# Transformer block: modulated projections, convolution, gated recurrence, attention, mixture of experts

A Trainium2 kernel in Tile, and a series of changes to it. Each change is traced through the code, then its result is given.

The head phase sums squares of the 16 `xT` tiles, derives `rstd`, computes the modulation rows on TensorE and starts six input units, with weights split into F32R high and low parts so that three matmuls form one product. The input phase then runs one weight quarter per `tick`, and `beside_in` places convolution taps, modulation sums, recurrence and attention stages beside it. The output phase does the same for `w_out`, closes the `work` pool at `i == 11` and opens new pools, after which a routed expert stage and a final norm follow. PSUM is two tags of four banks each, `mm` mainly for the projections and `bg`, which also takes start units 4 and 5, for most other work. Tile orders reads and writes by data dependency and gives each tile its slot at its first write.

## The inputs

The reference program's inputs, by name, type and shape:

~~~text
x: float32 [1, 512, 2048]
c: float32 [1, 2048]
ctx: float32 [1, 256, 2048]
c_ctx: float32 [2048]
w_ada: float32 [1, 2048, 12288]
b_ada: float32 [1, 12288]
g_mix: float32 [1, 2048]
g_ffn: float32 [1, 2048]
w_in: float32 [1, 2048, 6656]
conv_w: float32 [1, 31, 512]
conv_b: float32 [1, 512]
conv_ln_g: float32 [1, 512]
conv_ln_b: float32 [1, 512]
na_rpb: float32 [1, 16, 15, 31]
hgrn_lb: float32 [1, 2, 512]
hgrn_norm_g: float32 [1, 512]
w_out: float32 [1, 2048, 2048]
w_router_group: float32 [1, 2048, 4]
b_router_group: float32 [1, 4]
w_router_expert: float32 [1, 2048, 32]
b_router_expert: float32 [1, 32]
w_exp_gate: float32 [1, 32, 2048, 512]
w_exp_up: float32 [1, 32, 2048, 512]
w_exp_down: float32 [1, 32, 512, 2048]
g_final: float32 [2048]
~~~

## The kernel

This version passes the check below. Parts that the changes do not touch are left out, as marked.

~~~python
from collections import deque
from contextlib import ExitStack
import concourse.bass as bass
import concourse.tile as tile
from concourse import mybir
from concourse._compat import with_exitstack
F32 = mybir.dt.float32
F32R = mybir.dt.float32r
BF16 = mybir.dt.bfloat16
U8 = mybir.dt.uint8
AF = mybir.ActivationFunctionType
ALU = mybir.AluOpType
AX = mybir.AxisListType
PSUM = bass.MemoryType.PSUM
P = 128
D = 2048
KT = D // P
T = 512
L = 256
S = T + L
ROWS = 8
CK = 31
HC = 4
NHEAD = 16
NE = 32
NL = 4 + NE
CAP = 64
EPS = 1e-6
RUN = 265
AHEAD = 20
NSTART = 6
LEAD = 2
SUMS = (3, 6, 9)
BUDGET, ATTN, MOST = 0.7, 1.0, 3
NW = 6
SPLITS = {0: (4,), 1: (5,), 2: (6, 7), 4: (8,), 5: (9,), 6: (10, 11), 8: (12,), 9: (13,), 10: (14,), 11: (15,)}
STEPS = (0, 3, 3, 2, 2, 1, 1, 1, 1, 1, 1, 0, 0)
FIRST = (6, 4, 4, 2)
BOTH = ("k", "v", "zf", "zb", "i")
HEAD = ("zf", "zb", "i", "hq", "g")
MIX_ORDER = [0, 1, 2, 3, 12, 13, 14, 15, 4, 5, 6, 7, 8, 9, 10, 11]
@with_exitstack
def hybrid_block_kernel(ctx: ExitStack, tc: tile.TileContext, I, out):
# ... lines 44 to 46 left out
    const = ctx.enter_context(tc.tile_pool(name="const", bufs=1))
    psum = ctx.enter_context(tc.tile_pool(name="psum", bufs=4, space=PSUM))
    def mmbank(name):
        return psum.tile([P, 512], F32, name=name, tag="mm")
    def bank(name):
        return psum.tile([P, 512], F32, name=name, tag="bg")
    s_work, s_x = (ctx.enter_context(ExitStack()) for _ in range(2))
    slab = ctx.enter_context(tc.tile_pool(name="slab", bufs=1))
    work = s_work.enter_context(tc.tile_pool(name="work", bufs=1))
    xpool = s_x.enter_context(tc.tile_pool(name="xpool", bufs=1, side="right"))
    vec = work.tile([P, I["vec"].shape[1]], F32, name="vec")
    nc.sync.dma_start(vec, I["vec"])
    cf = const.tile([P, 256], F32, name="cf")
    nc.sync.dma_start(cf, I["cf"])
    onesc = work.tile([P, P], F32, name="onesc")
    nc.gpsimd.memset(onesc, 1.0 / 512)
    ident = cf[:, 0:128]
    ones = cf[:, 128:256]
    c_in = vec[:, 0:32].rearrange("p (k t) -> p k t", t=2)
    b_ada = vec[:, 32:128]
    g_mix = vec[:, 128:144]
    g_ffn = vec[:, 144:160]
# ... lines 69 to 73 left out
    sel = vec[:, 300:302]
    strips = vec[:, 302:306]
    sc = work.tile([P, KT, 2], F32, name="sc")
    nc.scalar.activation(sc, c_in, AF.Silu)
    mods = const.tile([P, 6, KT, 2], F32, name="mods")
    warm = const.tile([P, 1], F32, name="warm")
    def table(f):
        nc.scalar.activation(warm, ones[:, 0:1], f)
    table(AF.Ln)
    def rsqrt_newton(dst, v, r):
        nc.vector.scalar_tensor_tensor(v, v, -0.5, r, op0=ALU.mult, op1=ALU.mult)
        nc.vector.tensor_mul(v, v, r)
        nc.vector.scalar_tensor_tensor(dst, v, 1.5, r, op0=ALU.add, op1=ALU.mult)
    def t2(name, dtype=F32, shape=None):
        return work.tile(shape or [P, 512], dtype, name=name, tag="t2", bufs=27)
    def t1(name, dtype=F32, shape=None):
        return work.tile(shape or [P, 256], dtype, name=name, tag="t1", bufs=7)
    def raw(name, shape=None):
        return slab.tile(shape or [P, 512], F32, name=name, tag="raw", bufs=6)
    def small(name, w=1):
        return work.tile([P, w], F32, name=name, tag=f"s{w}", bufs=8)
    def split_tiles(n):
        return [slab.tile([P, n], F32R, name=name, tag=name, bufs=2) for name in ("wh", "wl")]
    def split(w, n=512, scale=None):
        wh, wl = split_tiles(n)
        if scale:
            nc.scalar.mul(wh, w, scale)
            nc.vector.scalar_tensor_tensor(wl, w, scale, wh.bitcast(F32), op0=ALU.mult, op1=ALU.subtract)
        else:
            nc.scalar.copy(wh, w)
            nc.vector.tensor_sub(wl, w, wh.bitcast(F32))
        return wh, wl
    cs = work.tile([P, KT, 32], F32, name="cs", tag="bias", bufs=2)
    nc.gpsimd.memset(cs, 0.0)
    nc.vector.tensor_copy(cs[:, :, 0:2], sc)
    xs = []
    for k in range(KT):
        x_t = t2(f"x{k}")
        nc.sync.dma_start(x_t, I["xT"][k])
        xs.append(x_t)
    seq = deque()
    for k in range(KT):
        seq += [("ada", k, q) for q in range(8)] + [("st", k, q) for q in range(2)]
    here = {}
    def head_load():
        n, k, q = seq.popleft()
        if n == "st":
            w = raw("w_st")
            nc.sync.dma_start(w[:, 0:384], I["w_st"][k, q])
        else:
            if q == 1:
                w = raw("w_ada")
            elif q in (0, 4):
                w = work.tile([P, 512], F32, name="w_ada", tag="kx", bufs=4)
            else:
                w = t2("w_ada")
            nc.sync.dma_start(w, I["w_ada1"][k, :, 2 * q:2 * q + 2])
        here[n, k, q] = w
    def head_get(*key):
        while seq and (len(here) < AHEAD or key not in here):
            head_load()
        return here.pop(key)
    ss = bank("ss")
    for k in range(KT):
        sq = t2("sq")
        nc.scalar.activation(sq, xs[k], AF.Square)
        if k % 4 == 0:
            acc0 = sq
        else:
            nc.vector.tensor_add(acc0, acc0, sq)
        if k % 4 == 3:
            nc.tensor.matmul(ss, ones, acc0, start=k == 3, stop=k == KT - 1)
    xh = xpool.tile([P, KT, S], F32R, name="xh")
    xl = xpool.tile([P, KT, S], F32R, name="xl")
    def head_mm(k, q, acc):
        w = head_get("ada", k, q)
        for i in range(2):
            kt = 2 * q + i
            g = kt % 4
            nc.tensor.matmul(acc[32 * g:32 * g + 32, 0:256], cs[:, kt, :], w[:, 256 * i:256 * i + 256],
                             start=kt < 4, stop=kt >= KT - 4, tile_position=(0, 32 * g))
    def head_mods(k, a_s):
        pm = bank("pm")
        nc.tensor.matmul(pm[:, 0:2], a_s[:, 0:128], sel, start=True, stop=True)
        nc.tensor.matmul(pm[:, 2:4], a_s[:, 128:256], sel, start=True, stop=True)
        t = small("m2", 2)
        nc.vector.tensor_scalar(t, pm[:, 0:2], b_ada[:, 16 + k:17 + k], 1.0, op0=ALU.add, op1=ALU.add)
        nc.vector.tensor_scalar(mods[:, 1, k, :], pm[:, 2:4], b_ada[:, k:k + 1], None, op0=ALU.add)
        nc.vector.tensor_scalar(mods[:, 0, k, :], t, g_mix[:, k:k + 1], None, op0=ALU.mult)
    def modulated(k):
        x_t, a, b = xs[k], mods[:, 0, k, 0:1], mods[:, 1, k, 0:1]
        nc.scalar.activation(xh[:, k, 0:T], x_t, AF.Identity, bias=b, scale=a)
        nc.vector.tensor_scalar(x_t, x_t, a, b, op0=ALU.mult, op1=ALU.add)
        nc.vector.tensor_sub(xl[:, k, 0:T], x_t, xh[:, k, 0:T].bitcast(F32))
    def product(po, h, l, mh_, ml_, first, last):
        nc.tensor.matmul(po, h, mh_, start=first, stop=False)
        nc.tensor.matmul(po, h, ml_, start=False, stop=False)
        nc.tensor.matmul(po, l, mh_, start=False, stop=last)
    ps0 = {}
    wst = {}
    def start_product(k, u):
        if k == 0:
            ps0[u] = (mmbank if u < 4 else bank)(f"p_start{u}")
        wh, wl = wst[k, u // 3]
        sl = slice(128 * (u % 3), 128 * (u % 3) + 128)
        product(ps0[u], wh[:, sl], wl[:, sl], xh[:, k, 0:T], xl[:, k, 0:T], k == 0, k == KT - 1)
    def run(q, n):
        for _ in range(min(n, len(q))):
            q.popleft()()
    v0, rstd = t2("v0"), t2("rstd")
    nc.vector.tensor_scalar(v0, ss, 1.0 / D, EPS, op0=ALU.mult, op1=ALU.add)
    r0 = t2("r0")
    nc.scalar.activation(r0, v0, AF.Ln)
    nc.scalar.activation(r0, r0, AF.Exp, scale=-0.5)
    rsqrt_newton(rstd, v0, r0)
    def head_rows(k):
        acc = bank("acc")
        for q in range(8):
            head_mm(k, q, acc)
        a_s = t1("a_s")
        nc.scalar.copy(a_s, acc[:, 0:256])
        return a_s
    def head_tile(k):
        nc.vector.tensor_mul(xs[k], xs[k], rstd)
        for half in range(2):
            wst[k, half] = split(head_get("st", k, half)[:, 0:384], 384)
    a_s = head_rows(0)
    head_tile(0)
    for k in range(KT):
        head_mods(k, a_s)
        modulated(k)
        if k + 1 < KT:
            a_s = head_rows(k + 1)
        for u in range(NSTART):
            start_product(k, u)
        if k + 1 < KT:
            head_tile(k + 1)
    def context():
        acc = None
        for j, x_t in enumerate(xcs):
            sq = t2("sq", shape=[P, 2, L])
            nc.scalar.activation(sq, x_t, AF.Square)
            if j:
                nc.gpsimd.tensor_tensor(acc, acc, sq, op=ALU.add)
            else:
                acc = sq
            if j % 4 == 3:
                yield 0.1
        yield 0.1
        yield 0.0
        ssc = bank("ssc")
        for j in range(2):
            nc.tensor.matmul(ssc[:, 0:L], ones, acc[:, j], start=j == 0, stop=j == 1)
        v, r = t1("v1"), t1("r1")
        nc.vector.tensor_scalar(v, ssc[:, 0:L], 1.0 / D, EPS, op0=ALU.mult, op1=ALU.add)
        yield 0.3
        nc.scalar.activation(r, v, AF.Ln)
        nc.scalar.activation(r, r, AF.Exp, scale=-0.5)
        yield 0.1
        rsqrt_newton(r, v, r)
        yield 1.0
        rows = r[:, None, :].to_broadcast([P, 2, L])
        for j in range(LEAD + 8):
            if j < 8:
                nc.gpsimd.tensor_tensor(xcs[j], xcs[j], rows, op=ALU.mult)
            j -= LEAD
            if j < 0:
                continue
            for i in range(2):
                k, x_t = 2 * j + i, xcs[j][:, i]
                nc.scalar.activation(x_t, x_t, AF.Identity, bias=mods[:, 1, k, 1:2], scale=mods[:, 0, k, 1:2])
            h, l = (t[:, 2 * j:2 * j + 2, T:S] for t in (xh, xl))
            nc.scalar.copy(h, xcs[j])
            nc.gpsimd.tensor_tensor(l, xcs[j], h.bitcast(F32), op=ALU.subtract)
            yield 0.0
    cmask = work.tile([P, 3, 256], BF16, name="cmask")
    lmask = work.tile([P, 8, P], U8, name="lmask")
    for v in range(3):
        m = t1("cm")
        nc.sync.dma_start(m, I["cmask"][:, v])
        nc.gpsimd.tensor_copy(cmask[:, v], m)
    for v in range(0, 8, 4):
        m = t2("lm", shape=[P, 4, P])
        nc.sync.dma_start(m, I["lmask"][:, v:v + 4])
        nc.gpsimd.tensor_copy(lmask[:, v:v + 4], m)
    mix = {}
    taps = deque()
    stages = deque()
    mod_ops = deque()
    def step(n=1):
        cost, rest = 0.0, []
        for _ in range(n):
            while stages:
                try:
                    y = next(stages[0])
                    cost += y if isinstance(y, float) else 0.2
                    if callable(y):
                        cost += 0.8
                        rest.append(y)
                    break
                except StopIteration:
                    stages.popleft()
        return cost, rest
    def rest_of_mods():
        loads = deque()
        def load(j, kt):
            w = raw("w_ada2")
            nc.sync.dma_start(w, I["w_ada2"][j, :, kt])
            loads.append(w)
        seq = [(j, kt) for j in range(16) for kt in range(KT)]
        ahead = iter(seq)
        accs = {}
        def one(j, kt):
            nxt = next(ahead, None)
            if nxt:
                load(*nxt)
            if kt == 0:
                accs[j] = t2("m_acc")
                nc.vector.tensor_scalar(accs[j], loads.popleft(), sc[:, kt, 0:1], None, op0=ALU.mult)
            else:
                nc.vector.scalar_tensor_tensor(accs[j], loads.popleft(), sc[:, kt, 0:1], accs[j],
                                               op0=ALU.mult, op1=ALU.add)
        def total(j):
            a = accs.pop(j)
            sums = bank("sums")
            for i in range(4):
                nc.tensor.matmul(sums[32 * i:32 * i + 32, 0:128], ones[:, 0:32], a[:, cc(i)], start=True, stop=True,
                                 tile_position=(0, 32 * i))
            rows = t1("rows", shape=[P, 128])
            nc.scalar.copy(rows, sums[:, 0:128])
            yield
            pm = bank("pm")
            nc.tensor.matmul(pm[:, 0:4], rows, strips, start=True, stop=True)
            yield
            which, k0 = j // 4, 4 * (j % 4)
            m = mods[:, 2 + which, k0:k0 + 4, 0]
            nc.vector.tensor_tensor(m, pm[:, 0:4], b_ada[:, 32 + 16 * which + k0:36 + 16 * which + k0], op=ALU.add)
            if which == 2:
                nc.vector.tensor_scalar(m, m, 1.0, None, op0=ALU.add)
                nc.vector.tensor_mul(m, m, g_ffn[:, k0:k0 + 4])
        def first():
            load(*next(ahead))
            load(*next(ahead))
        mod_ops.append(first)
        sums = None
        for j, kt in seq:
            mod_ops.append(lambda j=j, kt=kt: one(j, kt))
            if j and kt in SUMS:
                mod_ops.append(sums)
            if kt == KT - 1:
                sums = lambda g=total(j): next(g, None)
        mod_ops.extend([sums] * 3)
    def conv_in(j, pa_, pg):
        hp = t2("hp")
        nc.scalar.activation(hp, pg, AF.Sigmoid)
        nc.vector.tensor_mul(hp, pa_, hp)
        mix[j] = t2(f"mix{j}")
        def tap(k):
            d = k - CK // 2
            if d == 0:
                nc.vector.tensor_scalar(mix[j], hp, conv_w[:, j, k:k + 1], conv_b[:, j:j + 1], op0=ALU.mult, op1=ALU.add)
                return
            o, i = slice(max(0, -d), T - max(0, d)), slice(max(0, d), T - max(0, -d))
            nc.vector.scalar_tensor_tensor(mix[j][:, o], hp[:, i], conv_w[:, j, k:k + 1], mix[j][:, o],
                                           op0=ALU.mult, op1=ALU.add)
        for k in [CK // 2] + [k for k in range(CK) if k != CK // 2]:
            taps.append(lambda k=k: tap(k))
    def conv_norm(calm):
        tot = t2("ctot")
        for j in range(3):
            nc.gpsimd.tensor_tensor(tot, mix[j + 1], tot if j else mix[0], op=ALU.add)
        yield
        yield
        mu = bank("mu")
        nc.tensor.matmul(mu, onesc, tot, start=True, stop=True)
        yield
        sqs = []
        for j in range(4):
            nc.vector.tensor_tensor(mix[j], mix[j], mu, op=ALU.subtract)
            sqs.append(t2("csq"))
            nc.scalar.activation(sqs[j], mix[j], AF.Square)
            yield
        for j in range(3):
# ... lines 357 to 359 left out
        var = bank("var")
        nc.tensor.matmul(var, onesc, sqs[0], start=True, stop=True)
        yield
        v, r = t2("rs_v"), t2("rs_r")
# ... lines 364 to 370 left out
        for j in range(4):
            nc.gpsimd.tensor_tensor(mix[j], mix[j], r, op=ALU.mult)
            yield
        while not calm():
            yield
        for j in range(4):
            nc.scalar.activation(mix[j], mix[j], AF.Silu, bias=ln_b[:, j:j + 1], scale=ln_g[:, j:j + 1])
    def chunks(t):
        return t.rearrange("p (c t) -> p c t", t=P)
    def cc(c):
        return slice(128 * c, 128 * c + 128)
    def gate_of(pz, pzc):
        f, fc, k, kc = t2("f"), t1("fc"), t2("k"), t1("kc")
        nc.scalar.activation(f, pz, AF.Sigmoid)
        nc.scalar.activation(k, pz, AF.Sigmoid, scale=-1.0)
        nc.scalar.activation(fc, pzc[:, 0:L], AF.Sigmoid)
        nc.scalar.activation(kc, pzc[:, 0:L], AF.Sigmoid, scale=-1.0)
        return f, fc, k, kc
    def context_key(d, fc, kc):
        w = t1("wc")
        a, b = (w[:, L - 2::-1], fc[:, L - 1:0:-1]) if d == 0 else (w[:, 1:L], fc[:, 0:L - 1])
        e = L - 1 if d == 0 else 0
        nc.gpsimd.memset(w[:, e:e + 1], 1.0)
        nc.vector.tensor_tensor_scan(a, b, b, 1.0, op0=ALU.mult, op1=ALU.min)
        nc.vector.tensor_mul(w, w, kc)
        return w
    def gate_in(d, pz, pzc):
        f, fc, k, kc = gate_of(pz, pzc)
        return f, k, context_key(d, fc, kc)
    def copy_in(ps):
        v, vc = t2("iv"), t1("ivc")
        nc.scalar.copy(v, ps[0])
        nc.scalar.copy(vc, ps[1][:, 0:L])
        return v, vc
    def silu_in(pz, name):
        r = t2(name)
        nc.scalar.activation(r, pz, AF.Silu)
        return r
    def hgrn(h, z, vals, q, g):
# ... lines 410 to 414 left out
        A = t2("A")
        X, lv = {}, {}
        def end(d, m):
            return m - 1 if d == 0 else 0
# ... lines 419 to 434 left out
            def rest():
                for d in range(2):
                    n, f, e = near[d], 1 - near[d], end(d, m)
                    nc.vector.tensor_mul(v4(pp[d])[:, :, n], v4(pp[d])[:, :, n],
                                         v4(pp[d])[:, :, f, e:e + 1].to_broadcast(shp))
            return rest
        def products(b, keys, queries, other=0):
            for c in range(4):
                for j in range(2):
                    s_, t_ = 128 * c + 64 * j, 128 * c + 64 * (j ^ other)
                    nc.tensor.matmul(b[64 * j:64 * j + 64, t_:t_ + 64], keys[:, s_:s_ + 64], queries[:, t_:t_ + 64],
                                     start=True, stop=True, tile_position=(0, 64 * j))
        def quarter(t, j, i):
            return t[64 * j:64 * j + 64, :, 64 * i:64 * i + 64]
        def take(b, l):
            for j in range(2):
                if l == 6:
                    nc.scalar.copy(quarter(chunks(A), j, 1 - j), quarter(chunks(b), j, 1 - j))
                    continue
                mk = quarter(lmask, j, j)[:, l:l + 1].to_broadcast([64, 4, 64])
                to, new = quarter(chunks(A), j, j), quarter(chunks(b), j, j)
                if l == 0:
                    nc.vector.tensor_tensor(to, new, mk, op=ALU.mult)
                else:
                    nc.vector.copy_predicated(to, mk, new)
        def level_mm(l):
            b = lv[l] = bank("lv")
            products(b, *X.pop(l), l == 6)
        def level_take(l):
            take(lv.pop(l), l)
# ... lines 465 to 509 left out
        S_ = []
        for d in range(2):
            S_.append(work.tile([P, P], F32, name="S0", tag="st", bufs=4))
# ... lines 513 to 515 left out
        for n in range(4):
# ... lines 517 to 524 left out
            if n < 3:
                for d in range(2):
                    c = order[d][n]
                    s1 = work.tile([P, P], F32, name="S1", tag="st", bufs=4)
# ... lines 529 to 552 left out
    def by_unit(t):
        return t.rearrange("p (r u c) -> p u r c", r=ROWS, c=8)
    def units(t):
        return t.rearrange("p (u r c) -> p u r c", r=ROWS, c=8)
    def bias_of(h):
# ... lines 558 to 563 left out
        B = work.tile([P, 4, 256], F32, name="bias", tag="bias", bufs=2)
# ... lines 565 to 569 left out
        return B
    def pair_of(t, first, second, n=256):
        return bass.AP(tensor=t.tensor, offset=t.offset + first, ap=[list(t.ap[0]), [second - first, 2], [1, n]])
    HALF = (slice(0, 64), slice(64, 128))
    def keys_in(ps):
        kx = [work.tile([P, S], F32R, name="kx", tag="kx", bufs=4) for _ in range(2)]
# ... lines 576 to 585 left out
    def values_in(ps):
        t, c = t2("vT"), t1("vC")
        nc.scalar.copy(units(t), by_unit(ps[0]))
        nc.scalar.copy(c, ps[1][:, 0:L])
        return t, c
    def queries_in(ps):
        qx = [t2(f"qx{h}", F32R) for h in range(2)]
        ql = t2("ql", F32R)
        for h, hs in enumerate(HALF):
            nc.scalar.copy(units(qx[h][hs]), by_unit(ps[0][hs]))
            nc.gpsimd.dma_start(qx[h][HALF[1 - h]], qx[h][hs])
            nc.vector.tensor_tensor(units(ql[hs]), by_unit(ps[0][hs]), units(qx[h][hs].bitcast(F32)), op=ALU.subtract)
        return qx, ql
    def attention(p, kx, vv, qq):
        vT, vC = vv
        b = [bank(f"vt{i}") for i in range(3)]
        srcs = [vT[:, 64 * u:64 * u + 128] for u in range(7)] + [vC[:, 0:128], vC[:, 128:256]]
        for i, s_ in enumerate(srcs):
            nc.tensor.transpose(b[i // 4][:, cc(i % 4)], s_, ident)
        bias = [bias_of(2 * p + h) for h in range(2)]
        yield
        va_, vb_, vx = t2("va"), t2("vb"), t1("vx", shape=[P, 128])
        nc.vector.tensor_copy(va_, b[0])
        nc.scalar.copy(vb_, b[1])
        nc.vector.tensor_copy(vx, b[2][:, 0:128])
        vtile = [(va_, vb_, vx)[i // 4][:, cc(i % 4)] for i in range(9)]
        while "q" not in qq:
            yield
        yield
        qx, ql = qq["q"]
        o = None
        U0 = (0, 1, 3, 4)
        sS, sums, ptS = {}, {}, {}
        for n in range(7):
            j = n - 3
            if j >= 0:
                if o is None:
                    o = bank("o")
                for t in range(4):
                    vt = vtile[U0[j] + 2 * t] if t < 2 else vtile[5 + t]
                    for h, hs in enumerate(HALF):
                        nc.tensor.matmul(o[hs, cc(j)], vt[:, hs], ptS[j, h][:, cc(t)], start=t == 0, stop=t == 3,
                                         tile_position=(0, 64 * h))
            j = n - 1
            if 0 <= j < 4:
                for h in range(2):
                    rs = small("rs")
                    nc.vector.reciprocal(rs, sums[j, h])
                    nc.scalar.mul(sS[j, h], sS[j, h], rs)
            if n < 4:
                for h, hs in enumerate(HALF):
                    s_ps = bank("sc")
                    u = 64 * U0[n]
                    nc.tensor.matmul(s_ps, qx[h][:, cc(n)], pair_of(kx[h], u, T), start=True, stop=False)
                    nc.tensor.matmul(s_ps, ql[hs, cc(n)], pair_of(kx[h][hs], u, T), start=False, stop=True)
                    s_ = sS[n, h] = t2("s")
                    nm, sm = small("nm"), small("sm")
                    v = (0, 1, 1, 2)[n]
                    nc.vector.tensor_tensor_reduce(s_.rearrange("p (a b) -> p a b", a=2),
                                                   s_ps.rearrange("p (a b) -> p a b", a=2),
                                                   pair_of(bias[h], 256 * v, 768), -1.0, 3.0e38,
                                                   op0=ALU.add, op1=ALU.min, accum_out=nm)
                    nc.scalar.activation(s_, s_, AF.Exp, bias=nm, scale=-1.0, accum_out=sm)
                    sums[n, h] = sm
            j = n - 2
            if 0 <= j < 4:
                for h in range(2):
# ... lines 653 to 656 left out
                    if h:
                        nc.scalar.copy(x, pt)
                    else:
                        nc.vector.tensor_copy(x, pt)
            yield ATTN
        mix[4 + p] = t2(f"mix{4 + p}")
        nc.vector.tensor_copy(by_unit(mix[4 + p]), units(o))
        yield
    order = unit_order()
    jobs = deque()
    got = {}
    count = {"conv": 0, "h": 0, "p": 0}
    def finish(n, ps):
        if n == "a":
            got["a"] = ps[0]
        elif n == "gate":
            conv_in(count["conv"], got["a"], ps[0])
            count["conv"] += 1
        elif n in ("zf", "zb"):
            got[n] = gate_in(int(n == "zb"), *ps)
        elif n == "i":
            got[n] = copy_in(ps)
        elif n in ("hq", "g"):
# ... lines 680 to 693 left out
    def add_tick(load, mm, scale=None):
        ticks.append((load, mm, scale))
# ... lines 696 to 700 left out
            def load(w, q=q):
                nc.sync.dma_start(w, I["w_in"][u - NSTART, :, 4 * q:4 * q + 4])
# ... lines 703 to 721 left out
    TWO = (slice(0, NL), slice(64, 64 + NL))
    waiting = deque()
    def out_tile(dt, po):
        xt = ob["xt"].pop(dt)
# ... lines 726 to 734 left out
        waiting.append((dt, xt))
        while waiting and (dt % 2 or dt == KT - 2):
            k, x_ = waiting.popleft()
            sl = TWO[k % 2]
            nc.tensor.matmul(pl["log"][sl], ob["wrs"][:, k], x_, start=k < 2, stop=k >= KT - 2,
                             tile_position=(0, sl.start))
        if dt == KT - 1:
            rows = pt.rearrange("p (t d) -> p t d", t=4)
            sqs = [ob["pool"].tile([P, P], F32, name="sq", tag="sq", bufs=4) for _ in range(4)]
# ... lines 744 to 754 left out
        for t in range(4):
            sq = ob["pool"].tile([P, P], F32, name="sq", tag="sq", bufs=4)
# ... lines 757 to 761 left out
    for dts in [range(4)] + [range(dt, dt + 1) for dt in range(4, KT - 4)] + [range(KT - 4, KT)]:
        for q in range(4):
            for dt in dts:
                def load(w, dt=dt, q=q):
                    nc.sync.dma_start(w, I["w_out"][dt, :, 4 * q:4 * q + 4])
                def mm(wh, wl, dt=dt, q=q):
                    if q == 0:
                        banks[dt] = mmbank("po")
                    po = banks[dt]
                    for i in range(4):
                        m = MIX_ORDER[4 * q + i]
                        product(po, wh[:, cc(i)], wl[:, cc(i)], mh[m], ml[m], q == 0 and i == 0, q == 3 and i == 3)
                    if q == 3:
                        jobs.append(lambda: stages.append(out_tile(dt, po)))
                add_tick(load, mm)
    loaded, parts = deque(), deque()
    pending = deque()
    def refill(n):
        while len(loaded) < n and pending:
            w = raw("w")
            pending.popleft()(w)
            loaded.append(w)
    def tick(beside):
        refill(3)
        if not parts:
            parts.append(split(loaded.popleft(), scale=ticks[0][2]))
            refill(3)
        load, mm, _ = ticks.popleft()
        if loaded:
            nxt = loaded.popleft()
            later = lambda: parts.append(split(nxt, scale=ticks[0][2]))
        else:
            later = lambda: None
        wh, wl = parts.popleft()
        later()
        n = len(jobs)
        mm(wh, wl)
        beside(n)
    for l, _, _ in ticks:
        pending.append(l)
    refill(3)
    parts.append(split(loaded.popleft()))
    xcs = []
    for k in range(0, KT, 2):
        xcs.append(t2(f"xc{k}", shape=[P, 2, L]))
        nc.sync.dma_start(xcs[-1], I["cT"][:, k:k + 2])
    for u in range(NSTART):
        finish(order[u][0], (ps0[u], None))
    rest_of_mods()
    normed, calm = [None], [False]
    ctx_steps = context()
    def beside_in(i, n):
        run(jobs, n)
        cost, rest = step(1)
        cost += next(ctx_steps, 0.0)
        spare = (3.9 if order[NSTART + i // 4][0] in BOTH else 2.6) - 0.6 - cost
        ops = max(0, int(spare / BUDGET))
        m = min(ops, (2 if i % 2 == 0 else 1) if taps else MOST)
        run(mod_ops, m)
        run(taps, ops - m)
        for f in rest:
            f()
        if not taps and normed[0] is None and count["conv"] == 4 and i > 20:
            normed[0] = conv_norm(lambda: calm[0])
        elif normed[0] and i % 2 == 0:
            calm[0] = order[NSTART + i // 4][0] == "q" and i % 4 == 2
            next(normed[0], None)
    for i in range(n_in):
        tick(lambda n: beside_in(i, n))
    s_x.close()
    xres = ctx.enter_context(tc.tile_pool(name="xres", bufs=1, side="right"))
    xr = xres.tile([P, 4, D], F32, name="xr", tag="x")
    mixs = ctx.enter_context(tc.tile_pool(name="mixs", bufs=1, side="right"))
    ga1, B2, A2, ga2 = (mods[:, i, :, 0] for i in (2, 3, 4, 5))
    def four(which, name, dtype=F32):
        return mixs.tile([P, 4, 512], dtype, name=name, tag=f"m{which}")
    def split_mix(*at):
        for n in at:
            q, m = n // 4, MIX_ORDER[n]
            if n % 4 == 0:
                halves[q] = [four(2 * q + j, "mx", F32R) for j in range(2)]
            mh[m], ml[m] = (t[:, n % 4] for t in halves[q])
            nc.scalar.copy(mh[m], mix[m])
            (nc.gpsimd if 4 <= n < 15 else nc.vector).tensor_tensor(ml[m], mix[m], mh[m].bitcast(F32), op=ALU.subtract)
    def open_out():
        s_work.close()
        kp = ob["keep"] = ctx.enter_context(tc.tile_pool(name="keep", bufs=1))
        iota = ob["iota"] = kp.tile([P, 516], F32, name="iota")
        nc.sync.dma_start(iota, I["iota"])
        ob["ga2b"] = kp.tile([P, D], F32, name="ga2b")
        ob["g_fin"] = kp.tile([P, KT], F32, name="g_fin")
        nc.sync.dma_start(ob["g_fin"], I["g_fin"])
        ob["s_w"] = ctx.enter_context(ExitStack())
        ob["wpool"] = ob["s_w"].enter_context(tc.tile_pool(name="wpool", bufs=NW))
        ob["s_ob"] = ctx.enter_context(ExitStack())
        p = ob["pool"] = ob["s_ob"].enter_context(tc.tile_pool(name="ob", bufs=1))
        ob["tri"] = p.tile([P, 2, P], BF16, name="tri")
        nc.gpsimd.memset(ob["tri"][:, 1], 1.0)
        ob["ssq"] = p.tile([P, 4, KT], F32, name="ssq")
        cl = ob["cl"] = p.tile([P, NL], F32, name="cl")
        ob["xt"] = {}
        wr = p.tile([P, KT, NL], F32, name="wr")
        nc.sync.dma_start(wr, I["w_r"])
        tri = p.tile([P, P], F32, name="tri32")
        nc.sync.dma_start(tri, I["tri"])
        nc.gpsimd.tensor_copy(ob["tri"][:, 0], tri)
        ob["rev"] = p.tile([P, NL], F32, name="rev")
        nc.sync.dma_start(ob["rev"], I["rev"])
        br = p.tile([P, NL], F32, name="br")
        nc.sync.dma_start(br, I["b_r"].to_broadcast([P, NL]))
        wrs = ob["wrs"] = p.tile([P, KT, NL], F32, name="wrs")
        nc.gpsimd.tensor_tensor(wrs, wr, A2[:, :, None].to_broadcast([P, KT, NL]), op=ALU.mult)
        nc.gpsimd.tensor_tensor(wr, wr, B2[:, :, None].to_broadcast([P, KT, NL]), op=ALU.mult)
        def constant():
            ws = p.tile([P, NL], F32, name="ws")
            nc.vector.tensor_reduce(ws, wr.rearrange("p k n -> p n k"), axis=AX.X, op=ALU.add)
            yield
            pcn = bank("pcn")
            nc.tensor.matmul(pcn[:, 0:NL], ones, ws, start=True, stop=True)
            nc.vector.tensor_tensor(cl, pcn[:, 0:NL], br, op=ALU.add)
            yield
        ob["constant"] = constant()
    def load_xt(dt):
        xt = ob["xt"][dt] = ob["pool"].tile([P, T], F32, name="xt", tag="xt", bufs=6)
        nc.sync.dma_start(xt, I["xT"][dt])
    def rows(t, k, n):
        return t[:, 0:2 * k * n // 512].rearrange("p a (b n) -> p (a b) n", n=n).rearrange("p (e k) n -> p e k n", e=2)
    wseq = deque()
    def add(name, e, k, nk, o, n):
        v = I[name][e:e + 2].rearrange("e (k p) n -> p e k n", p=P)
        wseq.append((nk, n, v[:, :, k:k + nk, o:o + n]))
# ... lines 893 to 911 left out
    def load_weights(n=1000):
        while places and wseq and n:
            n -= 1
            at = places.popleft()
            if at not in until or total - len(wseq) < until[at]:
                nk, c, v = wseq.popleft()
                if at == "w":
                    w = ob["wpool"].tile([P, 4, 512], F32, name="w", tag="w")
                elif at == "m":
                    w = moe.tile([P, 4, 512], F32, name="wm", tag="wm")
                else:
                    w = four(at, "w")
                w = rows(w, nk, c)
                for j in range(2):
                    nc.sync.dma_start(w[:, j], v[:, j])
                wtiles.append((w, at))
    def next_w():
        places.extend(used)
        used.clear()
        load_weights()
        w, at = wtiles.popleft()
        used.append(at)
        return w
    def beside_out(i, n):
        run(jobs, n)
        if i < 12:
            step(1)
            run(mod_ops, len(mod_ops))
            if i == 11:
                step(1000)
            split_mix(*SPLITS.get(i, ()))
            if i == 11:
                open_out()
        else:
            if i == 12:
                for dt in range(4):
                    load_xt(dt)
            if i >= 16 and i % 4 == 0:
                load_xt(i // 4)
            if i in (14, 15):
                next(ob["constant"])
            else:
                step(1)
            if i >= 16 and i % 4 == 2 and i < 16 + 4 * NW:
                load_weights(1)
            if i > 48 and i % 4 == 0:
                load_weights(2)
            if i == n_out - 2:
                table(AF.Sqrt)
                logs = ob["pool"].tile([P, T], F32, name="logs", tag="xt", bufs=6)
                adder = ob["pool"].tile([P, NL], F32, name="adder")
                nc.gpsimd.memset(logs, 0.0)
                nc.gpsimd.tensor_tensor(adder, ident[:, TWO[0]], ident[:, TWO[1]], op=ALU.add)
                ob["logs"] = logs, adder
    while taps:
        run(taps, 1)
    split_mix(*range(4))
    n_out = len(ticks)
    for i in range(n_out):
        tick(lambda n: beside_out(i, n))
    run(jobs, len(jobs))
    step(1000)
    keep, rt, iota, ga2b = ob["keep"], ob["pool"], ob["iota"], ob["ga2b"]
    def tiny(name, shape, dtype=F32, pool=None):
        return (pool or rt).tile([P] + shape, dtype, name=name)
    def rsqrt4(sums, new):
        v, r = new("q_v"), new("q_r")
        nc.vector.tensor_scalar(v, sums, 1.0 / D, EPS, op0=ALU.mult, op1=ALU.add)
        nc.scalar.activation(r, v, AF.Sqrt)
        nc.vector.reciprocal(r, r)
        return v, r
    def token_parts(n, engine=nc.vector):
        c, t = n // 4, n % 4
        x_ = xr[:, t, 512 * c:512 * c + 512]
        if ob["parts"]:
            h, l = ob["parts"][:, n % 2], ob["parts"][:, 2 + n % 2]
        elif n % 4 < 2:
            h, l = split_tiles(512)
        else:
            h, l = (slab.tile([P, 512], F32R, name="part", tag="raw", bufs=6) for _ in range(2))
# ... lines 992 to 998 left out
    rst = keep.tile([P, 4], F32, name="rst")
# ... lines 1000 to 1005 left out
    def gate_rows(a, b):
        if a:
            nc.scalar.copy(ga2_[:, a:b], ga2[:, a:b])
        for k in range(a, b):
            nc.tensor.matmul(held[k // 4][:, cc(k % 4)], (ga2_ if a else ga2)[:, k:k + 1].to_broadcast([P, P]), ident,
                             start=True, stop=True)
# ... lines 1012 to 1018 left out
    def bc(ap, n):
        return ap[:, :, None].to_broadcast([P, 4, n])
    def by_group(ap):
        return ap.rearrange("p t (g e) -> p t g e", g=4)
    def over(ap):
        return ap[:, :, :, None].to_broadcast([P, 4, 4, 8])
# ... lines 1025 to 1065 left out
    place = keep.tile([P, 4, NE], F32, name="place")
    nc.vector.scalar_tensor_tensor(place, pp[:, 0:4 * NE].rearrange("p (t e) -> p t e", t=4), 1.0, take,
                                   op0=ALU.add, op1=ALU.mult)
    aux = keep.tile([P, 4, 1 + NE], F32, name="aux")
    def weights():
        gs, den = tiny("gs", [4], pool=keep), tiny("den", [4, 4], pool=keep)
        nc.vector.tensor_reduce(gs, eg, axis=AX.X, op=ALU.add)
        nc.vector.tensor_scalar(den, e2, 1.0, None, op0=ALU.add)
        nc.vector.tensor_tensor(den, den, bc(gs, 4), op=ALU.mult)
        nc.vector.reciprocal(den, den)
        nc.vector.tensor_tensor(den, den, gh, op=ALU.mult)
        nc.vector.tensor_tensor(by_group(oh2), by_group(oh2), over(e2), op=ALU.mult)
        nc.vector.tensor_tensor(oh1, oh1, oh2, op=ALU.add)
        nc.vector.tensor_tensor(by_group(aux[:, :, 1:]), by_group(oh1), over(den), op=ALU.mult)
        nc.vector.tensor_copy(aux[:, :, 0], iota[:, 512:516])
    ob["s_ob"].close()
    s_moe = ctx.enter_context(ExitStack())
    moe = s_moe.enter_context(tc.tile_pool(name="moe", bufs=1))
    places.append("m")
    turn = deque([held[0], held[1]])
    def prod():
        turn.rotate()
        return turn[0]
    def gather(g):
        oh = moe.tile([P, 4, 4, CAP], F32R, name="oh", tag="oh", bufs=1)
# ... lines 1091 to 1100 left out
        for n in range(16):
# ... lines 1102 to 1115 left out
            if n == 3:
# ... lines 1117 to 1120 left out
                norm = moe.tile([P, 256], F32, name="norm", tag="norm", bufs=1)
                nc.scalar.copy(norm, pr[:, 0:256])
            if t == 3:
                for i in range(4):
                    k = 4 * c + i
                    h = moe.tile([P, 256], F32, name="hg", tag="hg", bufs=16)
# ... lines 1127 to 1132 left out
    fs = keep.tile([P, 4, 5], F32, name="fs")
    def square(t, i, x):
        nc.scalar.activation(raw("fsq")[:, 0:x.shape[1]], x, AF.Square, accum_out=fs[:, t, i:i + 1])
    def gather_next(g):
        nonlocal coming, slots
        coming = gather(g)
        slots = next(coming)
        steps(STEPS[0])
    def steps(n):
        for _ in range(n):
            next(coming)
    def combine(oht, c, o, n, hl, last=False, ts=range(4)):
        x = xf.get(c)
        if x is None:
# ... lines 1147 to 1156 left out
    def expert_pair(e, oh, hs):
# ... lines 1158 to 1161 left out
        for name in ("w1", "w3"):
# ... lines 1163 to 1179 left out
            if name == "w1":
# ... lines 1181 to 1188 left out
                tw = moe.tile([P, 2], F32, name="tw", tag="tw", bufs=2)
# ... lines 1190 to 1194 left out
                oht = slab.tile([P, T], F32R, name="oht", tag="raw", bufs=6)
# ... lines 1196 to 1202 left out
        at = slab.tile([P, 512], F32, name="at", tag="raw", bufs=6)
        nc.scalar.copy(at, pt)
        def down(c, o, n):
            pd = prod()
            w, nk = None, 0
            for f in range(4):
                if w is None or f - f0 == w.shape[2]:
                    w, f0 = next_w(), f
                for j in range(2):
                    nc.tensor.matmul(pd[64 * j:64 * j + 64, 0:n], at[:, 128 * f + 64 * j:128 * f + 64 * j + 64],
                                     w[:, j, f - f0], start=f == 0, stop=f == 3, tile_position=(0, 64 * j))
            return pd[:, 0:n]
        def scaled(pd, c, o, n):
            ys = raw("ys")[:, 0:n]
            nc.vector.scalar_tensor_tensor(ys, pd, tw[:, 1:2], ga2b[:, 512 * c + o:512 * c + o + n], op0=ALU.mult, op1=ALU.mult)
            return ys
# ... lines 1219 to 1243 left out
    def gain(a, b):
        for k in range(4 * a, 4 * b):
            nc.tensor.matmul(gf[k // 4][:, cc(k % 4)], ob["g_fin"][:, k:k + 1].to_broadcast([P, P]), ident, start=True, stop=True)
    coming = gather(0)
    slots = next(coming)
    any_i = keep.tile([1, 1], mybir.dt.int32, name="any_i")
    def overflow():
        far = raw("far", [P, 4, NE])
        nc.vector.tensor_scalar(far, place, float(CAP), None, op0=ALU.is_gt)
        any_p = keep.tile([P, 1], F32, name="any_p")
# ... lines 1254 to 1257 left out
        any_f = keep.tile([1, 1], F32, name="any_f")
        nc.vector.tensor_reduce(any_f, pn[0:1, 0:P], axis=AX.X, op=ALU.max)
        nc.vector.tensor_copy(any_i, any_f)
        yield
    def gate():
        for q in (2, 3):
            nc.scalar.copy(ga2b[:, 512 * q:512 * q + 512], held[q])
# ... lines 1265 to 1273 left out
    fin = keep.tile([P, 4, 4], F32, name="fin")
    def final():
        nc.vector.tensor_reduce(fin[:, 0], fs, axis=AX.X, op=ALU.add)
        rsqrt_newton(fin[:, 3], *rsqrt4(fin[:, 0], lambda n: fin[:, 1 if n == "q_v" else 2]))
# ... lines 1278 to 1282 left out
    ov = s_ov.enter_context(tc.tile_pool(name="ov", bufs=1))
    def big(shape, name):
        return ov.tile([P] + shape, F32, name=name, tag="big", bufs=2)
    with tc.If(flag > 0):
        far = ov.tile([P, 4, NE], F32, name="far")
        nc.vector.tensor_scalar(far, place, float(CAP), None, op0=ALU.is_gt)
        nc.vector.tensor_tensor(far, far, aux[:, :, 1:], op=ALU.mult)
        hT = ov.tile([P, KT, T], F32, name="hT")
# ... lines 1291 to 1297 left out
        ce = ov.tile([P, 1], F32, name="ce")
        nc.vector.memset(ce, 0.0)
        with tc.For_i(0, NE, 1) as e:
            here_ = ov.tile([P, NE], F32, name="here")
            nc.vector.tensor_scalar(here_, iota[:, 0:NE], ce, None, op0=ALU.is_equal)
            nc.vector.tensor_scalar(ce, ce, 1.0, None, op0=ALU.add)
            pick = ov.tile([P, 4, NE], F32, name="pick")
            nc.vector.tensor_tensor(pick, far, here_[:, None, :].to_broadcast([P, 4, NE]), op=ALU.mult)
            we = ov.tile([P, 4], F32, name="we")
# ... lines 1307 to 1346 left out
    last = ctx.enter_context(tc.tile_pool(name="last", bufs=4))
    for t in range(4):
        o_ = last.tile([P, D], F32, name="o", tag="o")
# ... lines 1350 to 1355 left out
def constants():
# ... lines 1357 to 1381 left out
    rev = np.tile(np.concatenate([np.arange(4, 0, -1), np.tile(np.arange(8, 0, -1), 4)]), (P, 1)).astype(np.float32)
# ... lines 1383 to 1386 left out
    def tiles(v):
        return np.ascontiguousarray(v.reshape(-1, P).T)
# ... lines 1389 to 1413 left out
def unit_order():
    conv = [u for j in range(4) for u in (("a", j), ("gate", 4 + j))]
    head = [[("zf", 40 + h), ("zb", 44 + h), ("i", 36 + h), ("hq", 32 + h), ("g", 48 + h)] for h in range(HC)]
    o = conv[:6] + head[0][3:4] + conv[6:] + head[0][4:] + head[0][:3]
    for h in range(1, HC):
        o += head[h]
    for p in range(8):
        o += [("k", 16 + p), ("v", 24 + p), ("q", 8 + p)]
    return o
_INS = ["x", "c", "ctx", "c_ctx", "w_ada", "b_ada", "g_mix", "g_ffn", "w_in", "conv_w", "conv_b", "conv_ln_g",
        "conv_ln_b", "na_rpb", "hgrn_lb", "hgrn_norm_g", "w_out", "w_router_group", "b_router_group",
        "w_router_expert", "b_router_expert", "w_exp_gate", "w_exp_up", "w_exp_down", "g_final"]
_OUTS = [((1, T, D), "float32")]
def kernel(**inputs):
# ... lines 1428 to 1435 left out
    aps = {n: nc.dram_tensor(n, a.shape, _mybir.dt.from_np(a.dtype), kind="ExternalInput").ap()
           for n, a in arrays.items()}
    shape, dtype = _OUTS[0]
    o = nc.dram_tensor("out_0_dram", shape, _mybir.dt.from_np(_np.dtype(dtype)), kind="ExternalOutput").ap()
# ... lines 1440 to 1444 left out
~~~

## The check

Each version is built for the chip and then run in the instruction-level simulator with its race detector on. The run must end, and the outputs must be finite and agree with the reference within bounds. A version can fail by a data race (a PSUM bank conflict among them), a semaphore race, a deadlock, NaN or inf, wrong values, a read of memory that it has not written, or a refusal by the build. The simulator fills memory that was never written with NaN and refuses most reads of bytes that still belong to an earlier tile. Tile gives a tile its slot at its first write; tiles of one tag take their slots in the order in which the code first writes them, while other ready work may be reordered; a deadlock over slots is found when the kernel is built.

## Change 1, to the kernel above

This one passes the check and is taken as given; a later change starts from it.

~~~diff
--- before.py
+++ after.py
@@ -633,11 +633,13 @@
                     nc.vector.reciprocal(rs, sums[j, h])
                     nc.scalar.mul(sS[j, h], sS[j, h], rs)
             if n < 4:
+                u = 64 * U0[n]
+                scs = [bank("sc") for _ in HALF]
+                for h in range(2):
+                    nc.tensor.matmul(scs[h], qx[h][:, cc(n)], pair_of(kx[h], u, T), start=True, stop=False)
                 for h, hs in enumerate(HALF):
-                    s_ps = bank("sc")
-                    u = 64 * U0[n]
-                    nc.tensor.matmul(s_ps, qx[h][:, cc(n)], pair_of(kx[h], u, T), start=True, stop=False)
-                    nc.tensor.matmul(s_ps, ql[hs, cc(n)], pair_of(kx[h][hs], u, T), start=False, stop=True)
+                    nc.tensor.matmul(scs[h], ql[hs, cc(n)], pair_of(kx[h][hs], u, T), start=False, stop=True)
+                for h, s_ps in enumerate(scs):
                     s_ = sS[n, h] = t2("s")
                     nm, sm = small("nm"), small("sm")
                     v = (0, 1, 1, 2)[n]
@@ -810,6 +812,7 @@
     rest_of_mods()
     normed, calm = [None], [False]
     ctx_steps = context()
+    room = [0.0]
     def beside_in(i, n):
         run(jobs, n)
         cost, rest = step(1)
~~~

## Change 2, to the kernel above

~~~diff
--- before.py
+++ after.py
@@ -170,7 +170,7 @@
         nc.tensor.matmul(po, h, ml_, start=False, stop=False)
         nc.tensor.matmul(po, l, mh_, start=False, stop=last)
     ps0 = {}
-    wst = {}
+    prods, wst = deque(), {}
     def start_product(k, u):
         if k == 0:
             ps0[u] = (mmbank if u < 4 else bank)(f"p_start{u}")
@@ -180,7 +180,9 @@
     def run(q, n):
         for _ in range(min(n, len(q))):
             q.popleft()()
-    v0, rstd = t2("v0"), t2("rstd")
+    ss = bank("ss")
+    nc.tensor.matmul(ss, ones, acc0, start=True, stop=True)
+    v0, rstd = t2("v0"), acc0
     nc.vector.tensor_scalar(v0, ss, 1.0 / D, EPS, op0=ALU.mult, op1=ALU.add)
     r0 = t2("r0")
     nc.scalar.activation(r0, v0, AF.Ln)
~~~

The change allocates a second `ss` bank before `v0`, fills it with one matmul of `ones` and `acc0`, lets `rstd` share `acc0`'s tile, and adds an unused `prods`. Two things are to be checked: whether `acc0` holds the sum of squares over all `KT` tiles when that matmul reads it, and whether `acc0` keeps its `t2` slot as `rstd` until the last `head_tile`.

The square loop covers `KT` = 16 tiles, and its branch `if k % 4 == 0:` executes `acc0 = sq`, so `acc0` names a fresh tile at k = 0, 4, 8 and 12. Three `tensor_add` calls then add the next three squares to it. The four partial sums meet only in PSUM, where the first `ss` bank takes a matmul at k = 3, 7, 11 and 15, from `start=k == 3` to `stop=k == KT - 1`.

The new lines rebind `ss` to a second bank and fill it from `acc0` alone, with `start=True, stop=True`. At that line `acc0` is the tile of k = 12 to 15, which is 512 of 2048 channels, and the complete total in the first bank has no reader left. `v0` divides this partial sum by the full `D`.

`rsqrt_newton` writes `acc0` as `rstd` only after `v0`, hence after that matmul has read it, and the tile stays allocated until its last accessor in `head_tile(15)`. The slot holds, but `rstd` is too large, and `head_tile` multiplies every `xs[k]` by it, so the values are wrong.

Verdict: it gives wrong values.

Result: the version gave wrong values.

~~~text
output 0 (1, 512, 2048): relative error 4.816e-01 (under 2e-2 is asked for); farthest at (0, 95, 1910): -5.827061176300049 for -59.64616012573242
~~~

## Change 3, on top of change 1

~~~diff
--- before.py
+++ after.py
@@ -27,7 +27,6 @@
 CAP = 64
 EPS = 1e-6
 RUN = 265
-AHEAD = 20
 NSTART = 6
 LEAD = 2
 SUMS = (3, 6, 9)
@@ -107,13 +106,20 @@
     nc.gpsimd.memset(cs, 0.0)
     nc.vector.tensor_copy(cs[:, :, 0:2], sc)
     xs = []
+    acc0 = t2("ss_acc")
     for k in range(KT):
         x_t = t2(f"x{k}")
         nc.sync.dma_start(x_t, I["xT"][k])
         xs.append(x_t)
     seq = deque()
     for k in range(KT):
-        seq += [("ada", k, q) for q in range(8)] + [("st", k, q) for q in range(2)]
+        for q in range(8):
+            seq.append(("ada", k, q))
+            if q == 3 and k:
+                seq.append(("st", k - 1, 1))
+            if q == 7:
+                seq.append(("st", k, 0))
+    seq.append(("st", KT - 1, 1))
     here = {}
     def head_load():
         n, k, q = seq.popleft()
@@ -121,28 +127,25 @@
             w = raw("w_st")
             nc.sync.dma_start(w[:, 0:384], I["w_st"][k, q])
         else:
-            if q == 1:
+            if q in (1, 5):
                 w = raw("w_ada")
-            elif q in (0, 4):
+            elif q in (0, 2, 4):
                 w = work.tile([P, 512], F32, name="w_ada", tag="kx", bufs=4)
             else:
                 w = t2("w_ada")
             nc.sync.dma_start(w, I["w_ada1"][k, :, 2 * q:2 * q + 2])
         here[n, k, q] = w
     def head_get(*key):
-        while seq and (len(here) < AHEAD or key not in here):
+        while seq and (len(here) < 12 or key not in here):
             head_load()
         return here.pop(key)
-    ss = bank("ss")
     for k in range(KT):
-        sq = t2("sq")
-        nc.scalar.activation(sq, xs[k], AF.Square)
-        if k % 4 == 0:
-            acc0 = sq
+        if k == 0:
+            nc.scalar.activation(acc0, xs[k], AF.Square)
         else:
+            sq = t2("sq")
+            nc.scalar.activation(sq, xs[k], AF.Square)
             nc.vector.tensor_add(acc0, acc0, sq)
-        if k % 4 == 3:
-            nc.tensor.matmul(ss, ones, acc0, start=k == 3, stop=k == KT - 1)
     xh = xpool.tile([P, KT, S], F32R, name="xh")
     xl = xpool.tile([P, KT, S], F32R, name="xl")
     def head_mm(k, q, acc):
@@ -170,7 +173,7 @@
         nc.tensor.matmul(po, h, ml_, start=False, stop=False)
         nc.tensor.matmul(po, l, mh_, start=False, stop=last)
     ps0 = {}
-    wst = {}
+    prods, wst = deque(), {}
     def start_product(k, u):
         if k == 0:
             ps0[u] = (mmbank if u < 4 else bank)(f"p_start{u}")
@@ -180,7 +183,9 @@
     def run(q, n):
         for _ in range(min(n, len(q))):
             q.popleft()()
-    v0, rstd = t2("v0"), t2("rstd")
+    ss = bank("ss")
+    nc.tensor.matmul(ss, ones, acc0, start=True, stop=True)
+    v0, rstd = t2("v0"), acc0
     nc.vector.tensor_scalar(v0, ss, 1.0 / D, EPS, op0=ALU.mult, op1=ALU.add)
     r0 = t2("r0")
     nc.scalar.activation(r0, v0, AF.Ln)
@@ -812,7 +817,6 @@
     rest_of_mods()
     normed, calm = [None], [False]
     ctx_steps = context()
-    room = [0.0]
     def beside_in(i, n):
         run(jobs, n)
         cost, rest = step(1)
~~~

The change reorders the head's weight loads and their tags, shortens the look-ahead to 12, sums all squares into one `acc0` for a single `ss` matmul, and makes `rstd` share `acc0`. Two things are to be checked: whether the `kx`, `raw` and `t2` slots free in the order `head_load` fills them, and whether `acc0` is fully summed and read by `ss` before `rstd` overwrites it.

Each k brings three `kx` loads (q = 0, 2, 4), three `t2` loads (q = 3, 6, 7) and `raw` loads for q = 1, 5 and the `st` halves. In `seq`, the load four `kx` places back lies at least 11 entries earlier, and the one six `raw` places back at least 14. Consumption leaves `seq` order only for `("st", k, 1)` with k < 15, which is taken before the four loads ahead of it. A load therefore waits only on a tile whose readers need loads issued before it, and no circle forms. In `t2`, 16 `x` tiles and `acc0` hold 17 of 27 slots, and `sq`, `v0` and `r0` end with their readers, which leaves ten for the weights.

`acc0` is written by `Square` at k = 0 and receives 15 `tensor_add` calls, so it covers all 16 tiles. One matmul with `start=True, stop=True` reduces it into `ss`. `v0` reads `ss`, and `rsqrt_newton` writes `rstd` in its last operation, which reads `v`. That write follows the matmul's read of `acc0` by data dependency, and `rstd` holds the true value.

Verdict: it passes the check.

Result: the version passed the check.

## Change 4, on top of change 3

~~~diff
--- before.py
+++ after.py
@@ -30,7 +30,9 @@
 NSTART = 6
 LEAD = 2
 SUMS = (3, 6, 9)
-BUDGET, ATTN, MOST = 0.7, 1.0, 3
+TICK, TICK2, SPLIT, OP, MOST = 2.75, 4.15, 0.85, 0.95, 3
+STEP, LEVEL, ATTN = 0.3, 3.0, -0.7
+JOB = {"gate": 0.7, "zf": 1.4, "zb": 1.4, "k": 2.2, "q": 1.4}
 NW = 6
 SPLITS = {0: (4,), 1: (5,), 2: (6, 7), 4: (8,), 5: (9,), 6: (10, 11), 8: (12,), 9: (13,), 10: (14,), 11: (15,)}
 STEPS = (0, 3, 3, 2, 2, 1, 1, 1, 1, 1, 1, 0, 0)
@@ -191,28 +193,28 @@
     nc.scalar.activation(r0, v0, AF.Ln)
     nc.scalar.activation(r0, r0, AF.Exp, scale=-0.5)
     rsqrt_newton(rstd, v0, r0)
-    def head_rows(k):
-        acc = bank("acc")
+    a_s = None
+    for k in range(KT + 2):
+        if k < KT:
+            acc = bank("acc")
         for q in range(8):
-            head_mm(k, q, acc)
-        a_s = t1("a_s")
-        nc.scalar.copy(a_s, acc[:, 0:256])
-        return a_s
-    def head_tile(k):
-        nc.vector.tensor_mul(xs[k], xs[k], rstd)
-        for half in range(2):
-            wst[k, half] = split(head_get("st", k, half)[:, 0:384], 384)
-    a_s = head_rows(0)
-    head_tile(0)
-    for k in range(KT):
-        head_mods(k, a_s)
-        modulated(k)
-        if k + 1 < KT:
-            a_s = head_rows(k + 1)
-        for u in range(NSTART):
-            start_product(k, u)
-        if k + 1 < KT:
-            head_tile(k + 1)
+            if k < KT:
+                head_mm(k, q, acc)
+            if 1 <= k <= KT and q in (0, 4):
+                wst[k - 1, q // 4] = split(head_get("st", k - 1, q // 4)[:, 0:384], 384)
+            if q == 1 and 1 <= k <= KT:
+                head_mods(k - 1, a_s)
+                modulated(k - 1)
+            run(prods, 1)
+            if 1 <= k <= KT and q in (3, 7):
+                half = q // 4
+                prods += [lambda u=u, k=k: start_product(k - 1, u) for u in range(3 * half, 3 * half + 3)]
+        if k < KT:
+            a_s = t1("a_s")
+            nc.scalar.copy(a_s, acc[:, 0:256])
+        if k < KT:
+            nc.vector.tensor_mul(xs[k], xs[k], rstd)
+    run(prods, len(prods))
     def context():
         acc = None
         for j, x_t in enumerate(xcs):
@@ -264,16 +266,15 @@
     mix = {}
     taps = deque()
     stages = deque()
-    mod_ops = deque()
+    mod_ops, late_ops = deque(), deque()
     def step(n=1):
         cost, rest = 0.0, []
         for _ in range(n):
             while stages:
                 try:
                     y = next(stages[0])
-                    cost += y if isinstance(y, float) else 0.2
+                    cost += y if isinstance(y, float) else LEVEL if callable(y) else STEP
                     if callable(y):
-                        cost += 0.8
                         rest.append(y)
                     break
                 except StopIteration:
@@ -293,7 +294,7 @@
             if nxt:
                 load(*nxt)
             if kt == 0:
-                accs[j] = t2("m_acc")
+                accs[j] = t2("m_acc") if j < 12 else ob["pool"].tile([P, 512], F32, name="m_acc", tag="m_acc", bufs=2)
                 nc.vector.tensor_scalar(accs[j], loads.popleft(), sc[:, kt, 0:1], None, op0=ALU.mult)
             else:
                 nc.vector.scalar_tensor_tensor(accs[j], loads.popleft(), sc[:, kt, 0:1], accs[j],
@@ -304,7 +305,7 @@
             for i in range(4):
                 nc.tensor.matmul(sums[32 * i:32 * i + 32, 0:128], ones[:, 0:32], a[:, cc(i)], start=True, stop=True,
                                  tile_position=(0, 32 * i))
-            rows = t1("rows", shape=[P, 128])
+            rows = t1("rows", shape=[P, 128]) if j < 12 else ob["pool"].tile([P, 128], F32, name="rows", tag="rows")
             nc.scalar.copy(rows, sums[:, 0:128])
             yield
             pm = bank("pm")
@@ -322,12 +323,14 @@
         mod_ops.append(first)
         sums = None
         for j, kt in seq:
-            mod_ops.append(lambda j=j, kt=kt: one(j, kt))
-            if j and kt in SUMS:
-                mod_ops.append(sums)
+            ops = mod_ops if j < 12 else late_ops
+            ops.append(lambda j=j, kt=kt: one(j, kt))
+            if j % 12 and kt in SUMS:
+                ops.append(sums)
             if kt == KT - 1:
                 sums = lambda g=total(j): next(g, None)
-        mod_ops.extend([sums] * 3)
+                if j in (11, 15):
+                    ops.extend([sums] * 3)
     def conv_in(j, pa_, pg):
         hp = t2("hp")
         nc.scalar.activation(hp, pg, AF.Sigmoid)
@@ -638,13 +641,11 @@
                     nc.vector.reciprocal(rs, sums[j, h])
                     nc.scalar.mul(sS[j, h], sS[j, h], rs)
             if n < 4:
-                u = 64 * U0[n]
-                scs = [bank("sc") for _ in HALF]
-                for h in range(2):
-                    nc.tensor.matmul(scs[h], qx[h][:, cc(n)], pair_of(kx[h], u, T), start=True, stop=False)
                 for h, hs in enumerate(HALF):
-                    nc.tensor.matmul(scs[h], ql[hs, cc(n)], pair_of(kx[h][hs], u, T), start=False, stop=True)
-                for h, s_ps in enumerate(scs):
+                    s_ps = bank("sc")
+                    u = 64 * U0[n]
+                    nc.tensor.matmul(s_ps, qx[h][:, cc(n)], pair_of(kx[h], u, T), start=True, stop=False)
+                    nc.tensor.matmul(s_ps, ql[hs, cc(n)], pair_of(kx[h][hs], u, T), start=False, stop=True)
                     s_ = sS[n, h] = t2("s")
                     nm, sm = small("nm"), small("sm")
                     v = (0, 1, 1, 2)[n]
@@ -817,15 +818,24 @@
     rest_of_mods()
     normed, calm = [None], [False]
     ctx_steps = context()
+    room = [0.0]
     def beside_in(i, n):
         run(jobs, n)
         cost, rest = step(1)
         cost += next(ctx_steps, 0.0)
-        spare = (3.9 if order[NSTART + i // 4][0] in BOTH else 2.6) - 0.6 - cost
-        ops = max(0, int(spare / BUDGET))
-        m = min(ops, (2 if i % 2 == 0 else 1) if taps else MOST)
+        if n:
+            cost += JOB.get(order[NSTART + (i - 1) // 4][0], 0.0)
+        room[0] = min(room[0], 0.0) + (TICK2 if order[NSTART + i // 4][0] in BOTH else TICK) - SPLIT - cost
+        ops = max(0, int(room[0] / OP + 0.5))
+        if i >= n_in - 8:
+            ops = max(ops, -(-len(mod_ops) // (n_in - i)))
+        if taps:
+            m = ops // 2
+            run(taps, ops - m)
+        else:
+            m = ops = min(ops, MOST)
         run(mod_ops, m)
-        run(taps, ops - m)
+        room[0] -= OP * ops
         for f in rest:
             f()
         if not taps and normed[0] is None and count["conv"] == 4 and i > 20:
@@ -955,6 +965,7 @@
                     load_xt(dt)
             if i >= 16 and i % 4 == 0:
                 load_xt(i // 4)
+            run(late_ops, 1 if i % 3 == 0 else 2)
             if i in (14, 15):
                 next(ob["constant"])
             else:
~~~

The change interleaves the head's splits and start products through `prods`, restores per-head score matmuls, re-budgets `beside_in`, and defers modulation rows from `j` 12 up to `late_ops` in the output phase. Two things are to be checked: whether each `wst` half keeps its `wh` and `wl` slots until its queued products run, and whether `sc`, `strips` and `b_ada` are still allocated when `late_ops` reads them.

The split of half 0 stands at q = 0 and that of half 1 at q = 4. Half 0's three products are queued at q = 3 and run at q = 4, 5, 6; half 1's are queued at q = 7 and run at q = 0, 1, 2 of the next k. Each split thus finds at most one other half unread, and the two `wh` and two `wl` slots suffice.

`sc` is a `work` tile, and `strips` and `b_ada` are views of `vec`, also in `work`. `open_out` runs at `i == 11`: it calls `s_work.close()` and then opens `keep`, `wpool` and `ob` in the room that `work` gave up. `run(late_ops, ...)` begins at i = 12, and its first operation, `one(12, 0)`, reads `sc[:, kt, 0:1]` and writes `m_acc` in `ob["pool"]`.

A tile is released only after all its accessors. The new pools wait for `work`'s bytes, those wait for the last reader of `sc`, and that reader is the operation that needs `m_acc` from the new pool. `total(12)` adds the same circle through `rows`, `strips` and `b_ada`. The tag `m_acc` does not lack a slot, since it has two; the bytes never come free, and the build deadlocks.

Verdict: it deadlocks.

Result: the version deadlocked.

~~~text
DeadlockException: Deadlock detected!
  line 1458, in kernel: with _tile.TileContext(nc) as tc:
~~~
